# A change to a kernel

A Trainium2 kernel in Tile for eight cores. Each change is traced through the code before it is run; then its result is given, and at the end why.

## The inputs

From the reference program:

~~~python
D_MODEL = 1024
BATCH = 1
SEQ = 512
DEPTH = 1
N_MEM = 256
HG_HEADS = 4
HG_DK = 128
HG_DV = 128
ML_HEADS = 4
ML_DK = 128
ML_DV = 128
D_HG = HG_HEADS * HG_DV
D_ML = ML_HEADS * ML_DV
D_MIX = D_HG + D_ML
CHUNK = 64
ML_CONV = 4
FFN_CONV = 3
D_FF = 2816
CA_HEADS = 4
CA_DH = D_MODEL // CA_HEADS
ALPHA = (2.0 * DEPTH) ** 0.25
BETA = (8.0 * DEPTH) ** -0.25
LN_EPS = 1e-5
NEG_BIG = -1e30
IN_SIZES = (HG_HEADS * HG_DK, HG_HEADS * HG_DK, D_HG, D_HG,
            ML_HEADS * ML_DK, ML_HEADS * ML_DK, D_ML, D_ML, ML_HEADS, ML_HEADS)
IN_SPLITS = tuple(int(c) for c in np.cumsum(IN_SIZES)[:-1])
D_IN = int(sum(IN_SIZES))
FG_START = int(sum(IN_SIZES[:-1]))
kernel_name = 'hybrid_hgrn2_mlstm_deepnorm'
_first_inputs = setup_float32
_narrow_inputs = setup_float32
~~~

The reference program's inputs, by name, type and shape, before any split over the cores:

~~~text
x: bfloat16 [1, 512, 1024]
mem: bfloat16 [1, 256, 1024]
w_in: bfloat16 [1, 1024, 4104]
b_in: bfloat16 [1, 4104]
hg_lb_logits: bfloat16 [2, 512]
hg_norm_w: bfloat16 [1, 512]
ml_conv_w: bfloat16 [1, 4, 1024]
ml_conv_b: bfloat16 [1, 1024]
ml_norm_w: bfloat16 [1, 512]
w_out: bfloat16 [1, 1024, 1024]
ln1_g: bfloat16 [1, 1024]
ln1_b: bfloat16 [1, 1024]
ca_wq: bfloat16 [1, 1024, 1024]
ca_wkv: bfloat16 [1, 1024, 2048]
ca_wo: bfloat16 [1, 1024, 1024]
ln2_g: bfloat16 [1, 1024]
ln2_b: bfloat16 [1, 1024]
ffn_w_up: bfloat16 [1, 1024, 5632]
ffn_conv_w: bfloat16 [1, 3, 5632]
ffn_conv_b: bfloat16 [1, 5632]
ffn_w_down: bfloat16 [1, 2816, 1024]
ln3_g: bfloat16 [1, 1024]
ln3_b: bfloat16 [1, 1024]
~~~

## The kernel

This version passes the check below. Parts that the changes do not touch are left out, as marked.

~~~python
import concourse.bass as bass
import concourse.tile as tile
from concourse import mybir
from concourse.kernels.custom_comms import mesh
BF = mybir.dt.bfloat16
F32 = mybir.dt.float32
U16 = mybir.dt.uint16
AL = mybir.AluOpType
AF = mybir.ActivationFunctionType
AX = mybir.AxisListType
ALPHA = 2.0 ** 0.25
EPS = 1e-5
GRP = [list(range(8))]
def input_shard_spec():
    return {}
# ... lines 16 to 21 stand in the diff
    ) as pt, tc.psum_pool(name="pw", bufs=1) as pw:
        x = sb.tile([128, 4, 1024], BF, name="x")
# ... lines 24 to 48 stand in the diff
                in_=ins["w_in"][0, :, bass.ds(ty * 2048 + h * 128 + WOFF[j], 128)].rearrange("(k p) c -> p k c", p=128),
# ... lines 50 to 65 stand in the diff
        vb = sb.tile([128, 128], BF, name="vb")
        S.dma_start(out=vb[:], in_=ins["b_in"][0:1, bass.ds(ty * 2048 + 1024 + h * 128, 128)].broadcast_to([128, 128]))
        load_win(2)
        load_win(3)
        mem = sb.tile([128, 2, 1024], BF, name="mem")
        S.dma_start(out=mem[:], in_=ins["mem"][0].rearrange("(a p) d -> p a d", p=128))
        wk = sb.tile([128, 8, 128], BF, name="wk")
        wv = sb.tile([128, 8, 128], BF, name="wv")
        S.dma_start(out=wk[:], in_=ins["ca_wkv"][0, :, bass.ds(pid * 128, 128)].rearrange("(k p) c -> p k c", p=128))
        S.dma_start(out=wv[:], in_=ins["ca_wkv"][0, :, bass.ds(1024 + pid * 128, 128)].rearrange("(k p) c -> p k c", p=128))
        wout = sb.tile([128, 8, 1024], BF, name="wout")
        wq = sb.tile([128, 8, 1024], BF, name="wq")
# ... lines 78 to 111 stand in the diff
        P.memset(on128[:], 1.0 / 128)
        on1024 = sb.tile([128, 128], BF, name="on1024")
# ... lines 114 to 127 stand in the diff
            for k in range(8):
# ... lines 129 to 143 stand in the diff
                T.matmul(p[:], lhsT=win[j][:, k, 0:128], rhs=xT[:, k, :], start=k == 0, stop=k == 7)
            return p
        def proj_v(j, n):
            pp = []
            for ap in range(2):
                p = ps.tile([128, 2, n], F32, name="mm")
                for aa in range(2):
                    a = ap * 2 + aa
                    for k in range(8):
                        T.matmul(p[:, aa, :], lhsT=xT[:, k, a * 128 : (a + 1) * 128], rhs=win[j][:, k, 0:n], start=k == 0, stop=k == 7)
# ... lines 154 to 369 stand in the diff
                    T.matmul(pB[:, i:4], lhsT=onesq[:], rhs=lf[:, 0 : 4 - i], start=False, stop=i == 3, skip_group_check=True)
                Bs = sa.tile([128, 4], F32, name="Bs")
# ... lines 372 to 433 stand in the diff
                        j = jp * 2 + jj
# ... lines 435 to 461 stand in the diff
            mesh.tile_mesh_alltoall_device(tc, ya[:], y[:].rearrange("p (s r) -> p s r", s=8), replica_groups=GRP)
            kva = sl_.tile([128, 8, 512], BF, name="kva")
            mesh.tile_mesh_allgather_device(tc, kva[:], kvs[:], "R p f -> S p R f", replica_groups=GRP)
            def mm_rows(src, w):
                p = [ps.tile([128, 4, 64], F32, name="mm") for _ in range(2)]
                for kh in range(2):
                    for j in range(8):
                        for k in range(kh * 4, kh * 4 + 4):
                            T.matmul(p[j // 4][:, j % 4, :], lhsT=w[:, k, j * 128 : (j + 1) * 128], rhs=src[:, k, :],
                                     start=k == 0 and j % 4 == 0, stop=k == 7, skip_group_check=True)
                return p
            def layer_norm(p, res, gi, name, mid=None):
                z = sl_.tile([128, 8, 64], BF, name=name + "z")
                z2 = sl_.tile([128, 8, 64], BF, name=name + "z2")
                st = ps.tile([128, 2, 64], F32, name="mm")
                for hf in range(2):
                    sl = slice(hf * 4, hf * 4 + 4)
                    V.scalar_tensor_tensor(z[:, sl], res[:, sl], ALPHA, p[hf][:], op0=AL.mult, op1=AL.add)
                    A.activation(z2[:, sl], z[:, sl], AF.Square)
                    for k in range(hf * 4, hf * 4 + 4):
                        T.matmul(st[:, 0, :], lhsT=on1024[:], rhs=z[:, k, :], start=k == 0, stop=k == 7, skip_group_check=True)
                for k in range(8):
                    T.matmul(st[:, 1, :], lhsT=on1024[:], rhs=z2[:, k, :], start=k == 0, stop=k == 7, skip_group_check=True)
                msq = sl_.tile([128, 64], F32, name=name + "msq")
                A.activation(msq[:], st[:, 0, :], AF.Square)
# ... lines 487 to 489 left out
                V.tensor_tensor(var[:], st[:, 1, :], msq[:], op=AL.subtract)
# ... lines 491 to 503 left out
                for hf in range(2):
                    sl = slice(hf * 4, hf * 4 + 4)
                    V.tensor_tensor(t3[:, sl], t2[:, sl], rstd[:].unsqueeze(1).broadcast_to([128, 4, 64]), op=AL.mult)
                for hf in range(2):
                    sl = slice(hf * 4, hf * 4 + 4)
# ... lines 509 to 517 left out
            psc = [ps.tile([128, 256], F32, name="mm") for _ in range(2)]
# ... lines 519 to 521 left out
            ptp = [pt.tile([128, 2, 128], BF, name="tp") for _ in range(2)]
            pT = sl_.tile([128, 2, 2, 128], BF, name="pT")
            poa = [ps.tile([128, 4, 64], F32, name="mm") for _ in range(2)]
# ... lines 525 to 541 left out
            for hp in range(2):
                for hh in range(2):
                    hd = hp * 2 + hh
                    for j in range(2):
                        for mt in range(2):
                            T.matmul(poa[hp][:, hh * 2 + j, :], lhsT=kva[:, hd * 2 + j, 256 + mt * 128 : 384 + mt * 128],
                                     rhs=pT[:, hp, mt, hh * 64 : hh * 64 + 64], start=mt == 0, stop=mt == 1, skip_group_check=True)
                (V.tensor_copy if hp else A.copy)(oa[:, hp * 4 : hp * 4 + 4], poa[hp][:])
            x2 = layer_norm(mm_rows(oa, wo), x1, 2, "l2", mid=lambda: warm(6))
            A.preload_act_table_set("gelu_apprx_tanh_and_others")
            xg = [sl_.tile([128, 8, 256], BF, name=f"xg{i}") for i in range(2)]
            for kh in range(2):
                mesh.tile_mesh_allgather_device(tc, xg[kh][:], x2[:, kh * 4 : kh * 4 + 4].rearrange("p k r -> p (k r)"),
                                                "R p f -> S p R f", replica_groups=GRP)
            warm(10, rhs=x2[:].rearrange("p k r -> p (k r)"))
            hf_ = [sl_.tile([128, 512], BF, name=f"hffn{i}") for i in range(3)]
            groups = [(i, part) for i in range(3) for part in range(2)]
            pus, accs, gts = [], [], [None] * 3
            def up(g, kh):
                i, part = groups[g]
                w = FW[i]
                if kh == 0:
                    pus.append(ps.tile([128, 512], F32, name="mm"))
                v = xg[kh][:].rearrange("p s (k r) -> p k s r", k=4)
                for k in range(4):
                    kk = kh * 4 + k
                    T.matmul(pus[g][0:w, :], lhsT=wup[:, part, kk, i * 128 : i * 128 + w], rhs=v[:, k], start=kk == 0, stop=kk == 7,
                             skip_group_check=True)
# ... lines 570 to 576 stand in the diff
                V.scalar_tensor_tensor(acc[0:w, 2:512], pu[0:w, 0:510], pbc[0:w, r : r + 1], acc[0:w, 2:512], op0=AL.mult, op1=AL.add)
                accs.append(acc)
            def gelu(i):
                gts[i] = sl_.tile([128, 512], F32, name="gt", bufs=2)
                w = FW[i]
                A.activation(gts[i][0:w, :], accs[2 * i][0:w, :], AF.Gelu_apprx_tanh)
            def hmul(i):
                w = FW[i]
                V.tensor_tensor(hf_[i][0:w, :], gts[i][0:w, :], accs[2 * i + 1][0:w, :], op=AL.mult)
            for g in range(4):
                up(g, 0)
# ... lines 588 to 597 left out
            A.preload_act_table_set("natural_log_exp_and_others")
            pds = []
            def down(ct, i):
                w = FW[i]
                if i == 0:
                    pds.append(ps.tile([128, 512], F32, name="mm"))
                T.matmul(pds[ct][:], lhsT=wdn[0:w, i, ct * 128 : (ct + 1) * 128], rhs=hf_[i][0:w, :], start=i == 0, stop=i == 2,
                         skip_group_check=True)
# ... lines 606 to 620 left out
            pz = [ps.tile([128, 4, 64], F32, name="mm") for _ in range(2)]
# ... lines 622 to 627 left out
                pfin = pt.tile([64, 4, 128], BF, name="tp")
# ... lines 629 to 634 left out
~~~

## The check

Each version is built for the chip and then run in the instruction-level simulator with its race detector on. The run must end, and the outputs must be finite and agree with the reference within bounds. A version can fail by a data race, a semaphore race, a deadlock, NaN or inf, wrong values, a read of memory that it has not written, or a refusal by the build. The simulator fills memory that was never written with NaN and refuses most reads of bytes that still belong to an earlier tile. Tile gives a tile its slot at its first write; tiles of one tag take their slots in the order in which the code first writes them, while other ready work may be reordered; a deadlock over slots is found when the kernel is built.

## Change 1, to the kernel above

~~~diff
--- before.py
+++ after.py
@@ -16,6 +16,7 @@
 def kernel(tc, ins, outs):
     nc = tc.nc
     V, A, P, T, S = nc.vector, nc.scalar, nc.gpsimd, nc.tensor, nc.sync
+    PE_, ACT_, DVE_ = mybir.EngineType.PE, mybir.EngineType.Activation, mybir.EngineType.DVE
     out = outs[0]
     with tc.sbuf_pool(name="sb", bufs=1) as sb, tc.psum_pool(name="ps", bufs=5) as ps, tc.psum_pool(
         name="pt", bufs=2
@@ -24,25 +25,21 @@
         xv = ins["x"][0].rearrange("(a p) d -> p a d", p=128)
         for a in range(4):
             S.dma_start(out=x[:, a, :], in_=xv[:, a, :])
-        A.preload_act_table_set("natural_log_exp_and_others")
         ones = sb.tile([128, 512], BF, name="ones")
         P.memset(ones[:], 1.0)
         ident = sb.tile([128, 128], BF, name="ident")
         P.affine_select(ident[:], ones[:, 0:128], pattern=[[1, 128]], compare_op=AL.is_equal, fill=0.0, base=0, channel_multiplier=-1)
-        pa = sb.tile([32, 128], BF, name="pa")
-        V.memset(pa[:], 0.0)
-        pb = sb.tile([48, 128], BF, name="pb")
-        pbw = sb.tile([4, 2, 352], BF, name="pbw")
         scratch = pw.tile([128, 512], F32, name="scratch")
         def warm(n, rhs=None):
             for _ in range(n):
                 T.matmul(scratch[:], lhsT=ones[:, 0:128], rhs=ones[:] if rhs is None else rhs, start=True, stop=True, skip_group_check=True)
+        warm(6)
         pid = nc.partition_id()
         h = pid % 4
         ty = pid // 4
         WN = [133, 128, 128, 128]
         win = [sb.tile([128, 8, WN[j]], BF, name=f"win{j}") for j in range(4)]
-        WOFF = [512 + ty * 512, 0, 1024 - ty * 512, 1536]
+        WOFF = [512 + ty * 512, 1024 - ty * 1024, ty * 512, 1536]
         def load_win(j):
             S.dma_start(
                 out=win[j][:, :, 0:128],
@@ -50,16 +47,15 @@
             )
         load_win(0)
         A.dma_start(out=win[0][:, :, 128:133], in_=ins["w_in"][0, :, bass.ds(4096 + h, 5)].rearrange("(k p) c -> p k c", p=128))
-        P.dma_start(
+        pa = sb.tile([16, 128], BF, name="pa")
+        A.dma_start(
             out=pa[0:4, :],
             in_=ins["b_in"][0, bass.ds(ty * 2048, 2048)].rearrange("(a b) -> a b", a=4)[:, bass.ds(h * 128, 128)],
         )
-        P.dma_start(out=pa[4:6, :], in_=ins["hg_lb_logits"][:, bass.ds(h * 128, 128)])
-        P.dma_start(out=pa[6:7, :], in_=ins["hg_norm_w"][:, bass.ds(h * 128, 128)])
-        P.dma_start(out=pa[7:8, :], in_=ins["ml_norm_w"][:, bass.ds(h * 128, 128)])
-        for m in range(2):
-            P.dma_start(out=pa[8 + 4 * m : 12 + 4 * m, :], in_=ins["ml_conv_w"][0, :, bass.ds(512 * m + h * 128, 128)])
-        P.dma_start(out=pa[16:18, :], in_=ins["ml_conv_b"][0].rearrange("(m b) -> m b", m=2)[:, bass.ds(h * 128, 128)])
+        A.dma_start(out=pa[4:12, :], in_=ins["ml_conv_w"][0].rearrange("j (m b) -> (j m) b", b=512)[:, bass.ds(h * 128, 128)])
+        A.dma_start(out=pa[12:14, :], in_=ins["ml_conv_b"][0].rearrange("(m b) -> m b", m=2)[:, bass.ds(h * 128, 128)])
+        A.dma_start(out=pa[14:16, :], in_=ins["hg_lb_logits"][:, bass.ds(h * 128, 128)])
+        A.preload_act_table_set("natural_log_exp_and_others")
         load_win(1)
         gb = sb.tile([128, 5], BF, name="gb")
         S.dma_start(out=gb[:], in_=ins["b_in"][0:1, bass.ds(4096 + h, 5)].broadcast_to([128, 5]))
@@ -78,34 +74,49 @@
         wo = sb.tile([128, 8, 1024], BF, name="wo")
         def load_big(t, name):
             v = ins[name][0].rearrange("(k p) c -> p k c", p=128)
-            S.dma_start(out=t[:, 0:4], in_=v[:, 0:4])
-            S.dma_start(out=t[:, 4:8], in_=v[:, 4:8])
+            for i in range(4):
+                S.dma_start(out=t[:, i * 2 : i * 2 + 2], in_=v[:, i * 2 : i * 2 + 2])
         load_big(wout, "w_out")
         load_big(wq, "ca_wq")
         load_big(wo, "ca_wo")
         FW = [128, 128, 96]
         wup = sb.tile([128, 2, 8, 352], BF, name="wup")
-        for part in range(2):
-            S.dma_start(
-                out=wup[:, part],
-                in_=ins["ffn_w_up"][0, :, bass.ds(part * 2816 + pid * 352, 352)].rearrange("(k p) c -> p k c", p=128),
-            )
+        for kh in range(2):
+            for part in range(2):
+                S.dma_start(
+                    out=wup[:, part, kh * 4 : kh * 4 + 4],
+                    in_=ins["ffn_w_up"][0, kh * 512 : kh * 512 + 512, bass.ds(part * 2816 + pid * 352, 352)].rearrange("(k p) c -> p k c", p=128),
+                )
         wdn = sb.tile([128, 3, 1024], BF, name="wdn")
         for i in range(3):
             S.dma_start(out=wdn[0 : FW[i], i, :], in_=ins["ffn_w_down"][0, bass.ds(pid * 352 + i * 128, FW[i]), :])
+        onesq = sb.tile([128, 128], F32, name="onesq")
+        P.memset(onesq[:], 1.0)
+        identf = sb.tile([128, 128], F32, name="identf")
+        P.affine_select(identf[:], onesq[:], pattern=[[1, 128]], compare_op=AL.is_equal, fill=0.0, base=0, channel_multiplier=-1)
+        trif = sb.tile([128, 128], F32, name="trif")
+        P.affine_select(trif[:], onesq[:], pattern=[[1, 128]], compare_op=AL.is_ge, fill=0.0, base=0, channel_multiplier=-1)
+        pb = sb.tile([50, 128], BF, name="pb")
+        pbw = sb.tile([4, 2, 352], BF, name="pbw")
+        P.dma_start(out=pb[48:49, :], in_=ins["hg_norm_w"][:, bass.ds(h * 128, 128)])
+        P.dma_start(out=pb[49:50, :], in_=ins["ml_norm_w"][:, bass.ds(h * 128, 128)])
+        P.dma_start(out=pbw[0:3], in_=ins["ffn_conv_w"][0].rearrange("j (m c) -> j m c", m=2)[:, :, bass.ds(pid * 352, 352)])
+        P.dma_start(out=pbw[3:4], in_=ins["ffn_conv_b"].rearrange("o (m c) -> o m c", m=2)[:, :, bass.ds(pid * 352, 352)])
         for i, n in enumerate(["ln1_g", "ln1_b", "ln2_g", "ln2_b", "ln3_g", "ln3_b"]):
             P.dma_start(out=pb[i * 8 : i * 8 + 8, :], in_=ins[n][0].rearrange("(a b) -> a b", a=8))
-        P.dma_start(out=pbw[0:3], in_=ins["ffn_conv_w"][0].rearrange("j (m c) -> j m c", m=2)[:, :, bass.ds(pid * 352, 352)])
-        P.dma_start(out=pbw[3:4], in_=ins["ffn_conv_b"].rearrange("o (m c) -> o m c", m=2)[:, :, bass.ds(pid * 352, 352)])
-        causal = sb.tile([128, 128], BF, name="causal")
-        P.affine_select(causal[:], ones[:, 0:128], pattern=[[1, 128]], compare_op=AL.is_ge, fill=0.0, base=0, channel_multiplier=-1)
+        reset = sb.tile([128, 512], BF, name="reset")
+        P.memset(reset[:], 1.0)
+        P.memset(reset[:].rearrange("p (c t) -> p c t", t=64)[:, :, 0:1], 0.0)
+        zerof = sb.tile([128, 128], F32, name="zerof")
+        P.memset(zerof[:], 0.0)
+        cmask = sb.tile([128, 128], F32, name="cmask")
+        P.affine_select(cmask[:], zerof[:], pattern=[[1, 128]], compare_op=AL.is_ge, fill=1e30, base=0, channel_multiplier=-1)
+        negbig = sb.tile([128, 512], BF, name="negbig")
+        P.memset(negbig[:], -1e30)
         mpair = sb.tile([128, 4, 128], BF, name="mpair")
         P.affine_select(mpair[:], ones[:].rearrange("p (a b) -> p a b", a=4), pattern=[[0, 4], [1, 128]], compare_op=AL.is_ge,
                         fill=0.0, base=0, channel_multiplier=-1)
         P.memset(mpair[0:64, :, 64:128], 0.0)
-        reset = sb.tile([128, 512], BF, name="reset")
-        P.memset(reset[:], 1.0)
-        P.memset(reset[:].rearrange("p (c t) -> p c t", t=64)[:, :, 0:1], 0.0)
         onesf = sb.tile([128, 1], F32, name="onesf")
         P.memset(onesf[:], 1.0)
         on128 = sb.tile([128, 128], BF, name="on128")
@@ -114,14 +125,6 @@
         P.memset(on1024[:], 1.0 / 1024)
         epsc = sb.tile([128, 1], F32, name="epsc")
         P.memset(epsc[:], EPS)
-        negbig = sb.tile([128, 512], BF, name="negbig")
-        P.memset(negbig[:], -1e30)
-        onesq = sb.tile([128, 128], F32, name="onesq")
-        P.memset(onesq[:], 1.0)
-        identf = sb.tile([128, 128], F32, name="identf")
-        P.affine_select(identf[:], onesq[:], pattern=[[1, 128]], compare_op=AL.is_equal, fill=0.0, base=0, channel_multiplier=-1)
-        trif = sb.tile([128, 128], F32, name="trif")
-        P.affine_select(trif[:], onesq[:], pattern=[[1, 128]], compare_op=AL.is_ge, fill=0.0, base=0, channel_multiplier=-1)
         xT = sb.tile([128, 8, 512], BF, name="xT")
         for a in range(4):
             tp = pt.tile([128, 8, 128], BF, name="tp")
@@ -129,15 +132,13 @@
                 T.transpose(tp[:, k, :], x[:, a, k * 128 : (k + 1) * 128], ident[:])
             V.tensor_copy(xT[:, 0:4, a * 128 : (a + 1) * 128], tp[:, 0:4, :])
             A.copy(xT[:, 4:8, a * 128 : (a + 1) * 128], tp[:, 4:8, :])
-        xr = sb.tile([128, 8, 64], BF, name="xr")
-        V.tensor_copy(xr[:], xT[:, :, bass.ds(pid * 64, 64)])
         y = sb.tile([128, 512], BF, name="y")
         kvs = sb.tile([128, 512], BF, name="kvs")
-        pc = sb.tile([128, 32], F32, name="pc")
+        pc = sb.tile([128, 16], F32, name="pc")
         gbf = sb.tile([128, 5], F32, name="gbf")
-        pbc = sb.tile([128, 128], F32, name="pbc")
+        pbc = sb.tile([128, 74], F32, name="pbc")
         gx = [sb.tile([128, 8, 64], BF, name=f"gx{i}") for i in range(6)]
-        PE_, ACT_ = mybir.EngineType.PE, mybir.EngineType.Activation
+        xr = sb.tile([128, 8, 64], BF, name="xr")
         def proj_T(j):
             p = ps.tile([128, 512], F32, name="mm")
             for k in range(8):
@@ -154,216 +155,222 @@
                 pp.append(p)
             return pp
         def params_a():
-            pap = pt.tile([128, 32], BF, name="tp")
-            T.transpose(pap[:], pa[:], ident[0:32, 0:32])
+            pap = pt.tile([128, 16], BF, name="tp")
+            T.transpose(pap[:], pa[:], ident[0:16, 0:16])
             V.tensor_copy(pc[:], pap[:])
-            V.tensor_copy(gbf[:], gb[:])
         def params_b():
-            pbp = pt.tile([128, 128], BF, name="tp")
-            T.transpose(pbp[:, 0:48], pb[:], ident[0:48, 0:48])
+            pbp = pt.tile([128, 74], BF, name="tp")
+            T.transpose(pbp[:, 0:50], pb[:], ident[0:50, 0:50])
             for part in range(2):
                 for i in range(3):
-                    r = 48 + (part * 3 + i) * 4
+                    r = 50 + (part * 3 + i) * 4
                     T.transpose(pbp[0 : FW[i], r : r + 4], pbw[:, part, i * 128 : i * 128 + FW[i]], ident[0:4, 0:4])
-            V.tensor_copy(pbc[:, 0:56], pbp[:, 0:56])
-            V.tensor_copy(pbc[0:96, 56:60], pbp[0:96, 56:60])
-            V.tensor_copy(pbc[:, 60:68], pbp[:, 60:68])
-            V.tensor_copy(pbc[0:96, 68:72], pbp[0:96, 68:72])
+            V.tensor_copy(pbc[:, 0:58], pbp[:, 0:58])
+            V.tensor_copy(pbc[0:96, 58:62], pbp[0:96, 58:62])
+            V.tensor_copy(pbc[:, 62:70], pbp[:, 62:70])
+            V.tensor_copy(pbc[0:96, 70:74], pbp[0:96, 70:74])
             for i in range(6):
                 P.tensor_copy(gx[i][:], pbc[:, i * 8 : i * 8 + 8].unsqueeze(2).broadcast_to([128, 8, 64]))
-        def sigmoid(sa, pin, nbias, name, dt=BF):
-            e = sa.tile([128, 512], F32, name="e_" + name)
-            A.activation(e[:], pin, AF.Exp, bias=nbias, scale=-1.0)
-            V.tensor_scalar(e[:], e[:], 1e18, None, op0=AL.min)
-            return e
-        def sigmoid2(sa, e, name, dt=BF):
-            l = sa.tile([128, 512], F32, name="l_" + name)
-            A.activation(l[:], e[:], AF.Ln, bias=1.0)
-            s = sa.tile([128, 512], dt, name="s_" + name)
-            A.activation(s[:], l[:], AF.Exp, scale=-1.0)
-            return s
-        def kv_tr(memT, a):
+        def kv_tr(memT, a, engs):
             tp = pt.tile([128, 8, 128], BF, name="tp")
             for k in range(8):
                 T.transpose(tp[:, k, :], mem[:, a, k * 128 : (k + 1) * 128], ident[:])
             sl = slice(a * 128, a * 128 + 128)
-            V.tensor_copy(memT[:, 0:4, sl], tp[:, 0:4])
-            A.copy(memT[:, 4:8, sl], tp[:, 4:8])
-        def kv_mm(memT):
+            for i, e in enumerate(engs):
+                (A.copy if e == "A" else V.tensor_copy)(memT[:, i * 4 : i * 4 + 4, sl], tp[:, i * 4 : i * 4 + 4])
+        def kv_k(memT):
             p = ps.tile([128, 512], F32, name="mm")
             for k in range(8):
-                T.matmul(p[:, 0:256], lhsT=wk[:, k, :], rhs=memT[:, k, :], start=k == 0, stop=k == 7)
+                T.matmul(p[:, 0:256], lhsT=wk[:, k, :], rhs=memT[:, k, :], start=k == 0, stop=k == 7, skip_group_check=True)
+            return p
+        def kv_v(memT, p):
             for a in range(2):
                 for k in range(8):
                     T.matmul(p[:, 256 + a * 128 : 384 + a * 128], lhsT=memT[:, k, a * 128 : (a + 1) * 128], rhs=wv[:, k, :],
-                             start=k == 0, stop=k == 7)
-            return p
+                             start=k == 0, stop=k == 7, skip_group_check=True)
+        HV = [slice(0, 256), slice(256, 512)]
+        CS = [slice(0, 4), slice(4, 8)]
         with tc.If(pid < 4) as cmp:
-            with tc.sbuf_pool(name="arm", bufs=1) as sa, tc.manual_schedule(engines={PE_, ACT_}):
+            with tc.sbuf_pool(name="arm", bufs=1) as sa, tc.manual_schedule(engines={PE_, ACT_, DVE_}):
+                t512 = lambda n, dt=F32: sa.tile([128, 512], dt, name=n)
                 vblk = sa.tile([128, 4, 2, 128], BF, name="vblk")
+                at = sa.tile([128, 4, 128], BF, name="at")
                 P.memset(vblk[0:64, :, 1, :], 0.0)
                 P.memset(vblk[64:128, :, 0, :], 0.0)
-                at = sa.tile([128, 4, 128], BF, name="at")
                 P.memset(at[:], 0.0)
-                pf = proj_T(0)
                 params_a()
                 nb = sa.tile([128, 4], F32, name="nb")
                 V.tensor_scalar(nb[:], pc[:, 0:4], -1.0, None, op0=AL.mult)
                 lbt = sa.tile([128, 8], F32, name="lbt")
-                V.tensor_tensor(lbt[:, 0:1], pc[:, 5:6], pc[:, 4:5], op=AL.subtract)
-                V.tensor_tensor(lbt[:, 1:2], pc[:, 4:5], pc[:, 5:6], op=AL.subtract)
+                V.tensor_tensor(lbt[:, 0:1], pc[:, 15:16], pc[:, 14:15], op=AL.subtract)
+                V.tensor_tensor(lbt[:, 1:2], pc[:, 14:15], pc[:, 15:16], op=AL.subtract)
                 V.tensor_scalar(lbt[:, 0:2], lbt[:, 0:2], 40.0, None, op0=AL.min)
                 A.activation(lbt[:, 2:4], lbt[:, 0:2], AF.Exp)
                 A.activation(lbt[:, 4:6], lbt[:, 2:4], AF.Ln, bias=1.0)
                 A.activation(lbt[:, 0:2], lbt[:, 4:6], AF.Exp, scale=-1.0)
                 V.tensor_scalar(lbt[:, 6:7], lbt[:, 1:2], -1.0, None, op0=AL.mult)
-                ef = sigmoid(sa, pf[:], nb[:, 1:2], "f")
-                sig = sigmoid2(sa, ef, "f", F32)
-                lf = sa.tile([128, 512], F32, name="lf")
-                A.activation(lf[:], sig[:], AF.Ln, scale=lbt[:, 1:2], bias=lbt[:, 0:1])
-                kin = sa.tile([128, 512], BF, name="kin")
-                V.tensor_scalar(kin[:], sig[:], lbt[:, 6:7], lbt[:, 1:2], op0=AL.mult, op1=AL.add)
-                pq = proj_T(1)
-                eq = sigmoid(sa, pq[:], nb[:, 0:1], "q")
+                V.tensor_copy(xr[:], xT[:, :, bass.ds(pid * 64, 64)])
+                pf = proj_T(0)
+                ef, l_f, sig, lf, kin = t512("ef"), t512("l_f"), t512("sig"), t512("lf"), t512("kin", BF)
+                for sl in HV:
+                    A.activation(ef[:, sl], pf[:, sl], AF.Exp, bias=nb[:, 1:2], scale=-1.0)
+                    V.tensor_scalar(ef[:, sl], ef[:, sl], 1e18, None, op0=AL.min)
+                for sl in HV:
+                    A.activation(l_f[:, sl], ef[:, sl], AF.Ln, bias=1.0)
+                for sl in HV:
+                    A.activation(sig[:, sl], l_f[:, sl], AF.Exp, scale=-1.0)
+                    P.tensor_scalar(kin[:, sl], sig[:, sl], lbt[:, 6:7], lbt[:, 1:2], op0=AL.mult, op1=AL.add)
+                for sl in HV:
+                    A.activation(lf[:, sl], sig[:, sl], AF.Ln, scale=lbt[:, 1:2], bias=lbt[:, 0:1])
+                pvv = proj_v(1, 128)
+                vs = sa.tile([128, 4, 128], BF, name="vs")
+                for ap in range(2):
+                    cs = slice(ap * 2, ap * 2 + 2)
+                    V.tensor_tensor(vs[:, cs], pvv[ap][:], vb[:].unsqueeze(1).broadcast_to([128, 2, 128]), op=AL.add)
+                    P.tensor_copy(vblk[0:64, cs, 0, :], vs[0:64, cs])
+                    P.tensor_copy(vblk[64:128, cs, 1, :], vs[64:128, cs])
                 b = sa.tile([128, 8, 64], F32, name="b")
                 df = sa.tile([128, 8, 64], F32, name="df")
                 bf_ = b[:].rearrange("p c t -> p (c t)")
-                for hf in range(2):
-                    sl = slice(hf * 256, hf * 256 + 256)
-                    cs = slice(hf * 4, hf * 4 + 4)
+                for sl, cs in zip(HV, CS):
                     V.tensor_tensor_scan(bf_[:, sl], reset[:, sl], lf[:, sl], 0.0, op0=AL.mult, op1=AL.add)
                     V.tensor_tensor(df[:, cs], b[:, cs], b[:, cs, 31:32].broadcast_to([128, 4, 64]), op=AL.subtract)
-                sq_ = sigmoid2(sa, eq, "q")
-                qs = sa.tile([128, 512], BF, name="qs")
-                V.scalar_tensor_tensor(qs[:], pq[:], pc[:, 0:1], sq_[:], op0=AL.add, op1=AL.mult)
                 e1 = sa.tile([128, 8, 64], BF, name="e1")
                 e2 = sa.tile([128, 8, 64], BF, name="e2")
-                ke = sa.tile([128, 512], BF, name="ke")
-                qe = sa.tile([128, 512], BF, name="qe")
-                for hf in range(2):
-                    cs = slice(hf * 4, hf * 4 + 4)
-                    sl = slice(hf * 256, hf * 256 + 256)
-                    A.activation(e2[:, cs], df[:, cs], AF.Exp, scale=-1.0)
-                    A.activation(e1[:, cs], df[:, cs], AF.Exp)
-                    V.tensor_tensor(ke[:, sl], kin[:, sl], e2[:, cs].rearrange("p c t -> p (c t)"), op=AL.mult)
-                    V.tensor_tensor(qe[:, sl], qs[:, sl], e1[:, cs].rearrange("p c t -> p (c t)"), op=AL.mult)
+                ke, qe = t512("ke", BF), t512("qe", BF)
+                eq, l_q, sq_, qs = t512("eq"), t512("l_q"), t512("sq_", BF), t512("qs", BF)
+                pq = proj_T(2)
+                A.activation(e2[:, CS[0]], df[:, CS[0]], AF.Exp, scale=-1.0)
+                V.tensor_tensor(ke[:, HV[0]], kin[:, HV[0]], e2[:, CS[0]].rearrange("p c t -> p (c t)"), op=AL.mult)
+                A.activation(eq[:], pq[:], AF.Exp, bias=nb[:, 0:1], scale=-1.0)
+                A.activation(e2[:, CS[1]], df[:, CS[1]], AF.Exp, scale=-1.0)
+                V.tensor_tensor(ke[:, HV[1]], kin[:, HV[1]], e2[:, CS[1]].rearrange("p c t -> p (c t)"), op=AL.mult)
+                V.tensor_scalar(eq[:], eq[:], 1e18, None, op0=AL.min)
                 g2 = sa.tile([128, 8], F32, name="g2")
                 g1 = sa.tile([128, 8], F32, name="g1")
                 g3 = sa.tile([128, 8], F32, name="g3")
                 A.activation(g2[:], df[:, :, 63], AF.Exp)
                 A.activation(g1[:], b[:, :, 63], AF.Exp)
                 A.activation(g3[:], b[:, :, 31], AF.Exp)
-                pvv = proj_v(2, 128)
-                vs = sa.tile([128, 4, 128], BF, name="vs")
-                for ap in range(2):
-                    cs = slice(ap * 2, ap * 2 + 2)
-                    V.tensor_tensor(vs[:, cs], pvv[ap][:], vb[:].unsqueeze(1).broadcast_to([128, 2, 128]), op=AL.add)
-                    P.tensor_copy(vblk[0:64, cs, 0, :], vs[0:64, cs])
-                    P.tensor_copy(vblk[64:128, cs, 1, :], vs[64:128, cs])
                 pg = proj_T(3)
                 memT = sa.tile([128, 8, 256], BF, name="memT")
                 keT = sa.tile([128, 4, 128], BF, name="keT")
                 kvc = sa.tile([128, 8, 128], F32, name="kvc")
-                pat = ps.tile([128, 4, 128], F32, name="mm")
+                pkv = []
                 for half in range(2):
                     ktp = pt.tile([128, 2, 128], BF, name="tp")
                     for aa in range(2):
                         a = half * 2 + aa
                         T.transpose(ktp[:, aa, :], ke[:, a * 128 : (a + 1) * 128], ident[:])
                     V.tensor_copy(keT[:, half * 2 : half * 2 + 2], ktp[:])
-                    for aa in range(2):
-                        a = half * 2 + aa
-                        T.matmul(pat[:, a, :], lhsT=ke[:, a * 128 : (a + 1) * 128], rhs=qe[:, a * 128 : (a + 1) * 128], start=True, stop=True)
-                    pkv = ps.tile([128, 4, 128], F32, name="mm")
+                for half in range(2):
+                    p = ps.tile([128, 4, 128], F32, name="mm")
                     for aa in range(2):
                         pr = half * 2 + aa
-                        T.matmul(pkv[:, aa * 2 : aa * 2 + 2, :], lhsT=keT[:, pr, :], rhs=vblk[:, pr], start=True, stop=True)
-                    V.tensor_tensor(kvc[:, half * 4 : half * 4 + 4, :], pkv[:],
-                                    g2[:, half * 4 : half * 4 + 4].unsqueeze(2).broadcast_to([128, 4, 128]), op=AL.mult)
-                V.copy_predicated(at[:], mpair[:].bitcast(U16), pat[:])
-                eg = sigmoid(sa, pg[:], nb[:, 3:4], "g")
-                kv_tr(memT, 0)
-                kv_tr(memT, 1)
-                sg = sigmoid2(sa, eg, "g")
-                gw = sa.tile([128, 512], BF, name="gw")
-                gs = sa.tile([128, 512], BF, name="gs")
+                        T.matmul(p[:, aa * 2 : aa * 2 + 2, :], lhsT=keT[:, pr, :], rhs=vblk[:, pr], start=True, stop=True)
+                    V.tensor_tensor(kvc[:, CS[half], :], p[:], g2[:, CS[half]].unsqueeze(2).broadcast_to([128, 4, 128]), op=AL.mult)
+                A.activation(l_q[:], eq[:], AF.Ln, bias=1.0)
+                A.activation(sq_[:], l_q[:], AF.Exp, scale=-1.0)
+                for sl, cs in zip(HV, CS):
+                    A.activation(e1[:, cs], df[:, cs], AF.Exp)
+                kv_tr(memT, 0, "AA")
                 sst = sa.tile([128, 8, 128], F32, name="sst")
                 ssb = sa.tile([128, 8, 128], BF, name="ssb")
-                for c in range(1, 8):
-                    if c == 1:
-                        src = kvc[:, 0, :]
-                    else:
-                        prev = kvc[:, 0, :] if c == 2 else sst[:, c - 1, :]
-                        V.scalar_tensor_tensor(sst[:, c, :], prev, g1[:, c - 1 : c], kvc[:, c - 1, :], op0=AL.mult, op1=AL.add)
-                        src = sst[:, c, :]
-                    A.activation(ssb[:, c, :], src, AF.Copy, scale=g3[:, c : c + 1])
+                def rec(c):
+                    prev = kvc[:, 0, :] if c == 2 else sst[:, c - 1, :]
+                    V.scalar_tensor_tensor(sst[:, c, :], prev, g1[:, c - 1 : c], kvc[:, c - 1, :], op0=AL.mult, op1=AL.add)
+                def cast(c):
+                    A.activation(ssb[:, c, :], kvc[:, 0, :] if c == 1 else sst[:, c, :], AF.Copy, scale=g3[:, c : c + 1])
+                rec(2)
+                rec(3)
+                V.scalar_tensor_tensor(qs[:], pq[:], pc[:, 0:1], sq_[:], op0=AL.add, op1=AL.mult)
+                for sl, cs in zip(HV, CS):
+                    V.tensor_tensor(qe[:, sl], qs[:, sl], e1[:, cs].rearrange("p c t -> p (c t)"), op=AL.mult)
+                pat = ps.tile([128, 4, 128], F32, name="mm")
+                for a in range(4):
+                    T.matmul(pat[:, a, :], lhsT=ke[:, a * 128 : (a + 1) * 128], rhs=qe[:, a * 128 : (a + 1) * 128], start=True, stop=True)
+                eg, l_g, sg, gs, gw = t512("eg"), t512("l_g"), t512("sg", BF), t512("gs", BF), t512("gw", BF)
+                A.activation(eg[:], pg[:], AF.Exp, bias=nb[:, 3:4], scale=-1.0)
+                P.tensor_scalar(eg[:], eg[:], 1e18, None, op0=AL.min)
+                rec(4)
+                kv_tr(memT, 1, "AV")
+                rec(5)
+                V.copy_predicated(at[:], mpair[:].bitcast(U16), pat[:])
+                pkk = kv_k(memT)
+                kv_v(memT, pkk)
+                for c in range(1, 4):
+                    cast(c)
+                rec(6)
+                A.activation(l_g[:], eg[:], AF.Ln, bias=1.0)
+                rec(7)
+                A.activation(sg[:], l_g[:], AF.Exp, scale=-1.0)
+                for c in range(4, 8):
+                    cast(c)
+                params_b()
                 V.scalar_tensor_tensor(gs[:], pg[:], pc[:, 3:4], sg[:], op0=AL.add, op1=AL.mult)
-                V.tensor_scalar(gw[:], gs[:], pc[:, 6:7], None, op0=AL.mult)
-                pkk = kv_mm(memT)
-                V.tensor_copy(kvs[:], pkk[:])
-                params_b()
+                V.tensor_scalar(gw[:], gs[:], pbc[:, 48:49], None, op0=AL.mult)
                 po = ps.tile([128, 4, 128], F32, name="mm")
                 for a in range(4):
-                    T.matmul(po[:, a, :], lhsT=vs[:, a, :], rhs=at[:, a, :], start=True, stop=False, skip_group_check=True)
-                    for par in range(2):
-                        c = 2 * a + par
-                        if c == 0:
-                            continue
-                        T.matmul(po[:, a, par * 64 : par * 64 + 64], lhsT=ssb[:, c, :], rhs=qe[:, c * 64 : c * 64 + 64],
-                                 start=False, stop=True, skip_group_check=True)
+                    T.matmul(po[:, a, :], lhsT=vs[:, a, :], rhs=at[:, a, :], start=a == 0, stop=False, skip_group_check=True)
+                for c in range(1, 8):
+                    T.matmul(po[:, c // 2, c % 2 * 64 : c % 2 * 64 + 64], lhsT=ssb[:, c, :], rhs=qe[:, c * 64 : c * 64 + 64],
+                             start=False, stop=True, skip_group_check=True)
                 pof = po[:].rearrange("p a t -> p (a t)")
-                sq = sa.tile([128, 512], BF, name="sq")
+                sq, y1, ls, rs = t512("sq", BF), t512("y1", BF), t512("ls"), t512("rs", BF)
                 A.activation(sq[:], pof, AF.Square)
-                y1 = sa.tile([128, 512], BF, name="y1")
                 V.tensor_tensor(y1[:], pof, gw[:], op=AL.mult)
                 pss = ps.tile([128, 512], F32, name="mm")
                 T.matmul(pss[:], lhsT=on128[:], rhs=sq[:], start=True, stop=True)
-                ls = sa.tile([128, 512], F32, name="ls")
                 A.activation(ls[:], pss[:], AF.Ln, bias=epsc[:])
-                rs = sa.tile([128, 512], BF, name="rs")
+                warm(6)
                 A.activation(rs[:], ls[:], AF.Exp, scale=-0.5)
+                V.tensor_copy(kvs[:], pkk[:])
                 V.tensor_tensor(y[:], y1[:], rs[:], op=AL.mult)
         with cmp.Else():
-            with tc.sbuf_pool(name="arm", bufs=1) as sa, tc.manual_schedule(engines={PE_, ACT_}):
-                pvv = proj_v(0, 133)
+            with tc.sbuf_pool(name="arm", bufs=1) as sa, tc.manual_schedule(engines={PE_, ACT_, DVE_}):
+                t512 = lambda n, dt=F32: sa.tile([128, 512], dt, name=n)
+                v1 = sa.tile([128, 4, 129], BF, name="v1")
+                P.memset(v1[:, :, 128:129], 1.0)
+                pad = [sa.tile([128, 516], BF, name=f"pad{m}") for m in range(2)]
+                for m in range(2):
+                    P.memset(pad[m][:, 0:4], 0.0)
                 params_a()
+                V.tensor_copy(gbf[:], gb[:])
+                nbo = sa.tile([128, 1], F32, name="nbo")
+                V.tensor_scalar(nbo[:], pc[:, 3:4], -1.0, None, op0=AL.mult)
                 dg = sa.tile([128, 8, 128], BF, name="dg")
                 for j in range(8):
-                    V.tensor_scalar(dg[:, j, :], ident[:], pc[:, 8 + j : 9 + j], None, op0=AL.mult)
-                nb = sa.tile([128, 4], F32, name="nb")
-                V.tensor_scalar(nb[:, 0:1], pc[:, 3:4], -1.0, None, op0=AL.mult)
-                V.tensor_scalar(nb[:, 1:3], pc[:, 16:18], -1.0, None, op0=AL.mult)
+                    V.tensor_scalar(dg[:, j, :], ident[:], pc[:, 4 + j : 5 + j], None, op0=AL.mult)
+                V.tensor_copy(xr[:], xT[:, :, bass.ds(pid * 64, 64)])
+                pvv = proj_v(0, 133)
                 xf = sa.tile([128, 4], F32, name="xf")
                 ig = sa.tile([128, 4], F32, name="ig")
-                v1 = sa.tile([128, 4, 129], BF, name="v1")
-                P.memset(v1[:, :, 128:129], 1.0)
                 for ap in range(2):
                     cs = slice(ap * 2, ap * 2 + 2)
                     V.tensor_scalar(xf[:, cs], pvv[ap][:, :, 132], gbf[:, 4:5], None, op0=AL.add)
-                    V.tensor_scalar(ig[:, cs], pvv[ap][:, :, 128], gbf[:, 0:1], None, op0=AL.add)
                 tg = sa.tile([128, 4, 4], F32, name="tg")
                 A.activation(tg[:, 0], xf[:], AF.Abs)
                 A.activation(tg[:, 1], tg[:, 0], AF.Exp, scale=-1.0)
                 A.activation(tg[:, 2], tg[:, 1], AF.Ln, bias=1.0)
+                A.preload_act_table_set("silu_and_others")
                 V.tensor_scalar(tg[:, 3], xf[:], 0.0, None, op0=AL.min)
+                for ap in range(2):
+                    cs = slice(ap * 2, ap * 2 + 2)
+                    V.tensor_scalar(ig[:, cs], pvv[ap][:, :, 128], gbf[:, 0:1], None, op0=AL.add)
                 lf = sa.tile([128, 4], F32, name="lf")
                 V.tensor_tensor(lf[:], tg[:, 3], tg[:, 2], op=AL.subtract)
+                vt = sa.tile([128, 4, 128], F32, name="vt")
                 for ap in range(2):
                     cs = slice(ap * 2, ap * 2 + 2)
-                    V.tensor_tensor(v1[:, cs, 0:128], pvv[ap][:, :, 0:128], vb[:].unsqueeze(1).broadcast_to([128, 2, 128]), op=AL.add)
-                pads, qk = [], []
-                def pad_evac(m, pp):
-                    pad = sa.tile([128, 516], BF, name=f"pad{m}")
-                    P.memset(pad[:, 0:4], 0.0)
-                    A.activation(pad[:, 4:516], pp[:], AF.Identity, bias=pc[:, m : m + 1])
-                    pads.append(pad)
+                    V.tensor_tensor(vt[:, cs], pvv[ap][:, :, 0:128], vb[:].unsqueeze(1).broadcast_to([128, 2, 128]), op=AL.add)
+                vm = sa.tile([128, 4], F32, name="vm")
                 def conv(m):
                     pcv = ps.tile([128, 512], F32, name="mm")
                     for j in range(4):
-                        T.matmul(pcv[:], lhsT=dg[:, m * 4 + j, :], rhs=pads[m][:, 1 + j : 513 + j], start=j == 0, stop=j == 3)
+                        T.matmul(pcv[:], lhsT=dg[:, j * 2 + m, :], rhs=pad[m][:, 1 + j : 513 + j], start=j == 0, stop=j == 3)
                     return pcv
-                ppq = proj_T(1)
-                pad_evac(0, ppq)
+                pq = proj_T(1)
+                A.activation(pad[0][:, 4:516], pq[:], AF.Identity, bias=pc[:, 0:1])
                 pB = pt.tile([128, 8], F32, name="tp")
                 T.matmul(pB[:, 0:4], lhsT=trif[:], rhs=lf[:, 0:4], start=True, stop=False, skip_group_check=True)
                 for i in range(1, 4):
@@ -372,62 +379,60 @@
                 V.tensor_copy(Bs[:], pB[:, 0:4])
                 u = sa.tile([128, 4], F32, name="u")
                 V.tensor_tensor(u[:], ig[:], Bs[:], op=AL.subtract)
-                dgu = sa.tile([128, 4, 128], F32, name="dgu")
-                for i in range(4):
-                    V.tensor_scalar(dgu[:, i, :], identf[:], u[:, i : i + 1], None, op0=AL.mult)
-                ppk = proj_T(2)
-                pad_evac(1, ppk)
+                V.tensor_reduce(vm[:], vt[:], axis=AX.X, op=AL.add)
+                V.tensor_scalar(vm[:], vm[:], 1.0 / 128, None, op0=AL.mult)
+                for a in range(4):
+                    P.tensor_scalar(v1[:, a, 0:128], vt[:, a, :], vm[:, a : a + 1], None, op0=AL.subtract)
+                pk = proj_T(2)
+                A.activation(pad[1][:, 4:516], pk[:], AF.Identity, bias=pc[:, 1:2])
                 pU = ps.tile([128, 512], F32, name="mm")
                 for i in range(4):
-                    T.matmul(pU[:, i * 128 : (i + 1) * 128], lhsT=onesq[:], rhs=dgu[:, i, :], start=True, stop=True, skip_group_check=True)
-                Mx = sa.tile([128, 512], F32, name="Mx")
+                    T.matmul(pU[:, i * 128 : (i + 1) * 128], lhsT=u[:, i : i + 1].broadcast_to([128, 128]), rhs=identf[:], start=True, stop=True, skip_group_check=True)
+                Mx = t512("Mx")
                 V.tensor_tensor_scan(Mx[:], pU[:], negbig[:], -1e30, op0=AL.max, op1=AL.max)
                 pcq = conv(0)
-                eq = sigmoid(sa, pcq[:], nb[:, 1:2], "q")
+                q_, k_ = t512("q_", BF), t512("k_", BF)
+                A.activation(q_[:], pcq[:], AF.Silu, bias=pc[:, 12:13])
                 pck = conv(1)
-                ek = sigmoid(sa, pck[:], nb[:, 2:3], "k")
-                sq_ = sigmoid2(sa, eq, "q")
-                q_ = sa.tile([128, 512], BF, name="q_")
-                V.scalar_tensor_tensor(q_[:], pcq[:], pc[:, 16:17], sq_[:], op0=AL.add, op1=AL.mult)
+                A.activation(k_[:], pck[:], AF.Silu, bias=pc[:, 13:14])
+                A.preload_act_table_set("natural_log_exp_and_others")
+                po = proj_T(3)
                 W = [sa.tile([128, 512 - 128 * i], BF, name=f"W{i}") for i in range(4)]
                 wa = sa.tile([128, 4, 512], F32, name="wa")
                 for i in range(4):
                     n = 512 - 128 * i
-                    V.tensor_scalar(wa[:, i, 0:n], Mx[:, i * 128 :], u[:, i : i + 1], 0.0, op0=AL.subtract, op1=AL.max)
-                sk_ = sigmoid2(sa, ek, "k")
-                k_ = sa.tile([128, 512], BF, name="k_")
-                V.scalar_tensor_tensor(k_[:], pck[:], pc[:, 17:18], sk_[:], op0=AL.add, op1=AL.mult)
-                for i in range(4):
-                    n = 512 - 128 * i
+                    V.scalar_tensor_tensor(wa[:, i, 0:128], Mx[:, i * 128 : i * 128 + 128], u[:, i : i + 1], cmask[:], op0=AL.subtract, op1=AL.max)
+                    if i < 3:
+                        V.tensor_scalar(wa[:, i, 128:n], Mx[:, i * 128 + 128 :], u[:, i : i + 1], 0.0, op0=AL.subtract, op1=AL.max)
                     A.activation(W[i][:], wa[:, i, 0:n], AF.Exp, scale=-1.0)
-                    P.tensor_tensor(W[i][:, 0:128], W[i][:, 0:128], causal[:], op=AL.mult)
-                pgo = proj_T(3)
-                eo = sigmoid(sa, pgo[:], nb[:, 0:1], "o")
                 memT = sa.tile([128, 8, 256], BF, name="memT")
-                kv_tr(memT, 0)
+                kv_tr(memT, 0, "VV")
                 pM = pt.tile([128, 8], F32, name="tp")
                 for i in range(4):
                     T.matmul(pM[:, i : i + 1], lhsT=Mx[0:1, i * 128 : (i + 1) * 128], rhs=onesf[0:1, :], start=True, stop=True, skip_group_check=True)
+                eo, l_o, so, gw = t512("eo"), t512("l_o"), t512("so", BF), t512("gw", BF)
+                A.activation(eo[:], po[:], AF.Exp, bias=nbo[:], scale=-1.0)
+                P.tensor_scalar(eo[:], eo[:], 1e18, None, op0=AL.min)
+                pS = [ps.tile([128, 512], F32, name="mm") for _ in range(3)]
+                Sv = [pS[0][:, 0:512], pS[1][:, 0:384], pS[2][:, 0:256], pS[2][:, 256:384]]
+                Pm = []
+                for i in range(4):
+                    T.matmul(Sv[i], lhsT=k_[:, i * 128 : (i + 1) * 128], rhs=q_[:, i * 128 :], start=True, stop=True, skip_group_check=True)
+                for i in range(4):
+                    pm = sa.tile([128, 512 - 128 * i], BF, name=f"pm{i}")
+                    V.scalar_tensor_tensor(pm[:], Sv[i], 128.0 ** -0.5, W[i][:], op0=AL.mult, op1=AL.mult)
+                    Pm.append(pm)
+                kv_tr(memT, 1, "VA")
                 ms = sa.tile([128, 4], F32, name="ms")
                 V.tensor_tensor(ms[:], Bs[:], pM[:, 0:4], op=AL.add)
-                Pm = []
-                for i in range(4):
-                    n = 512 - 128 * i
-                    pS = ps.tile([128, 512], F32, name="mm")
-                    T.matmul(pS[:, 0:n], lhsT=k_[:, i * 128 : (i + 1) * 128], rhs=q_[:, i * 128 :], start=True, stop=True)
-                    pm = sa.tile([128, n], BF, name=f"pm{i}")
-                    V.scalar_tensor_tensor(pm[:], pS[:, 0:n], 128.0 ** -0.5, W[i][:], op0=AL.mult, op1=AL.mult)
-                    Pm.append(pm)
-                kv_tr(memT, 1)
-                pkk = kv_mm(memT)
-                V.tensor_copy(kvs[:], pkk[:])
-                params_b()
                 expnm = sa.tile([128, 4], F32, name="expnm")
                 A.activation(expnm[:], ms[:], AF.Exp, scale=-1.0)
-                so = sigmoid2(sa, eo, "o")
-                gw = sa.tile([128, 512], BF, name="gw")
-                V.tensor_scalar(gw[:], so[:], pc[:, 7:8], None, op0=AL.mult)
-                pns, sms, mvs = [], [], []
+                V.tensor_scalar(expnm[:], expnm[:], 1e17, None, op0=AL.min)
+                A.activation(l_o[:], eo[:], AF.Ln, bias=1.0)
+                A.activation(so[:], l_o[:], AF.Exp, scale=-1.0)
+                pkk = kv_k(memT)
+                params_b()
+                pns = []
                 for jp in range(2):
                     pn = ps.tile([128, 2, 129], F32, name="mm")
                     for jj in range(2):
@@ -435,27 +440,39 @@
                         for i in range(j + 1):
                             T.matmul(pn[:, jj, :], lhsT=Pm[i][:, (j - i) * 128 : (j - i + 1) * 128], rhs=v1[:, i, :], start=i == 0, stop=i == j)
                     pns.append(pn)
+                kv_v(memT, pkk)
+                V.tensor_scalar(gw[:], so[:], pbc[:, 49:50], None, op0=AL.mult)
+                den = sa.tile([128, 4], F32, name="den")
+                dsq = sa.tile([128, 4], F32, name="dsq")
+                ssq = sa.tile([128, 4], F32, name="ssq")
+                tot = sa.tile([128, 4], F32, name="tot")
+                lt = sa.tile([128, 4], F32, name="lt")
+                rn = sa.tile([128, 4], F32, name="rn")
+                junk = sa.tile([128, 128], BF, name="junk", bufs=2)
+                mv = sa.tile([128, 2, 2], F32, name="mv")
                 for jp in range(2):
-                    pn = pns[jp]
-                    sm = sa.tile([128, 16], F32, name=f"sm{jp}")
-                    mv = sa.tile([128, 2, 2], F32, name=f"mv{jp}")
-                    A.activation(sm[:, 14:16], pn[:, :, 128], AF.Abs)
-                    V.tensor_tensor(sm[:, 0:2], sm[:, 14:16], expnm[:, jp * 2 : jp * 2 + 2], op=AL.max)
-                    V.reciprocal(sm[:, 2:4], sm[:, 0:2])
+                    cs = slice(jp * 2, jp * 2 + 2)
+                    A.activation(den[:, cs], pns[jp][:, :, 128], AF.Abs)
+                    V.tensor_tensor(den[:, cs], den[:, cs], expnm[:, cs], op=AL.max)
+                    V.scalar_tensor_tensor(dsq[:, cs], den[:, cs], EPS, den[:, cs], op0=AL.mult, op1=AL.mult)
+                    A.activation(junk[:], pns[jp][:, 0, 0:128], AF.Square, accum_out=ssq[:, jp * 2 : jp * 2 + 1])
+                    bs = sa.tile([128, 6], F32, name=f"bs{jp}")
+                    V.bn_stats(bs[:], pns[jp][:, 1, 0:128])
+                    V.bn_aggr(mv[:, jp, :], bs[:])
+                    V.tensor_tensor(tot[:, jp * 2 + 1 : jp * 2 + 2], mv[:, jp, 1:2], dsq[:, jp * 2 + 1 : jp * 2 + 2], op=AL.add)
+                    V.scalar_tensor_tensor(tot[:, jp * 2 : jp * 2 + 1], ssq[:, jp * 2 : jp * 2 + 1], 1.0 / 128, dsq[:, jp * 2 : jp * 2 + 1], op0=AL.mult, op1=AL.add)
+                    A.activation(lt[:, cs], tot[:, cs], AF.Ln)
+                    A.activation(rn[:, cs], lt[:, cs], AF.Exp, scale=-0.5)
+                warm(4)
+                yl = sa.tile([128, 4, 128], BF, name="yl")
+                for jp in range(2):
+                    pyT = pt.tile([128, 256], BF, name="tp")
+                    A.activation(yl[:, jp * 2, :], pns[jp][:, 0, 0:128], AF.Copy, scale=rn[:, jp * 2 : jp * 2 + 1])
+                    V.tensor_scalar(yl[:, jp * 2 + 1, :], pns[jp][:, 1, 0:128], rn[:, jp * 2 + 1 : jp * 2 + 2], None, op0=AL.mult)
                     for jj in range(2):
-                        bs = sa.tile([128, 6], F32, name=f"bs{jp}{jj}")
-                        V.bn_stats(bs[:], pn[:, jj, 0:128])
-                        V.bn_aggr(mv[:, jj, :], bs[:])
-                    V.tensor_tensor(sm[:, 4:6], sm[:, 2:4], sm[:, 2:4], op=AL.mult)
-                    V.tensor_tensor(sm[:, 6:8], mv[:, :, 1], sm[:, 4:6], op=AL.mult)
-                    A.activation(sm[:, 8:10], sm[:, 6:8], AF.Ln, bias=epsc[:])
-                    A.activation(sm[:, 10:12], sm[:, 8:10], AF.Exp, scale=-0.5)
-                    V.tensor_tensor(sm[:, 12:14], sm[:, 10:12], sm[:, 2:4], op=AL.mult)
-                    yl = sa.tile([128, 2, 128], BF, name=f"yl{jp}")
-                    pyT = pt.tile([128, 256], BF, name="tp")
-                    for jj in range(2):
-                        V.tensor_scalar(yl[:, jj, :], pn[:, jj, 0:128], mv[:, jj, 0:1], sm[:, 12 + jj : 13 + jj], op0=AL.subtract, op1=AL.mult)
-                        T.transpose(pyT[:, jj * 128 : (jj + 1) * 128], yl[:, jj, :], ident[:])
+                        T.transpose(pyT[:, jj * 128 : (jj + 1) * 128], yl[:, jp * 2 + jj, :], ident[:])
+                    if jp == 0:
+                        V.tensor_copy(kvs[:], pkk[:])
                     V.tensor_tensor(y[:, jp * 256 : jp * 256 + 256], pyT[:], gw[:, jp * 256 : jp * 256 + 256], op=AL.mult)
         with tc.sbuf_pool(name="late", bufs=1) as sl_, tc.manual_schedule(engines={PE_, ACT_, mybir.EngineType.DVE}):
             ya = sl_.tile([128, 8, 64], BF, name="ya")
@@ -570,7 +587,7 @@
             def conv_ffn(g):
                 i, part = groups[g]
                 w, pu = FW[i], pus[g]
-                r = 48 + (part * 3 + i) * 4
+                r = 50 + (part * 3 + i) * 4
                 acc = sl_.tile([128, 512], F32, name=f"acc{part}", bufs=2)
                 A.activation(acc[0:w, :], pu[0:w, :], AF.Identity, scale=pbc[0:w, r + 2 : r + 3], bias=pbc[0:w, r + 3 : r + 4])
                 V.scalar_tensor_tensor(acc[0:w, 1:512], pu[0:w, 0:511], pbc[0:w, r + 1 : r + 2], acc[0:w, 1:512], op0=AL.mult, op1=AL.add)
~~~

### Trace

1. Hunks in order.
   - Setup: `DVE_` is named. The early table preload moves behind the ACT DMAs, and `warm(6)` is added on `scratch`. `WOFF` columns 1 and 2 change. `pa` goes from 32 to 16 rows, now fed from `A`.
   - Loads and constants: `load_big` and `wup` split finer. Constants are reordered, `causal` is dropped, `zerof` and `cmask` are added. `pb` has 50 rows, `pc` 16 columns, `pbc` 74. `xr` is filled inside the arms.
   - Helpers: `sigmoid`/`sigmoid2` go, `kv_mm` becomes `kv_k` and `kv_v`, and `kv_tr` takes an engine string.
   - HGRN arm: DVE joins the manual schedule, work is split in halves, and `po` uses one start.
   - mLSTM arm: Silu, a masked `wa`, centred `v1`, grouped `pS`, a new norm.
   - FFN: `r` starts at 50.

2. Do the weight columns still match the projections? For ty=0, `WOFF = [512 + ty * 512, 1024 - ty * 1024, ty * 512, 1536]` gives 512, 1024, 0, 1536: f, v, q, g by `IN_SIZES`. The arm calls `proj_T(0)` for f, `proj_v(1, 128)` for v, `proj_T(2)` for q and `proj_T(3)` for g. For ty=1 it gives 1024, 0, 512, 1536 past 2048: v, q, k, o. That arm uses `proj_v(0, 133)`, q, k, o in that order. They match.

3. Is every row of `pa` written, now that the memset is gone? Rows 0:4 bias, 4:12 conv weights, 12:14 conv bias, 14:16 lb logits: sixteen of sixteen. The conv view "j (m b) -> (j m) b" has strides 1024 and 512, which merge, so row 4+2j+m holds tap j of branch m. `dg[:, j, :]` uses `pc[:, 4 + j : 5 + j]` and `conv(m)` reads `dg[:, j * 2 + m, :]`: m=1, j=3 gives dg 7, row 11. Silu biases are columns 12 and 13. The lb differences use 15 and 14 where 5 and 4 stood. All agree.

4. `pb` rows 0:48 come from the six norms, 48 and 49 from the norm weights. `pbp` tap columns start at 50 + 4n, the last at 70 to 73. Copies 0:58, 58:62 on 96 partitions, 62:70 and 70:74 on 96 cover them without reading the unwritten partitions 96 to 127. Could two-byte transposes land wrong? The Trainium skill's PSUM page says a transpose fills aligned words in pairs; column 50 is byte 100, a multiple of 4, and counts 50 and 4 are even. `conv_ffn` uses `r = 50 + ...` too. `gw` reads column 48 or 49 after `params_b()` in both arms. Closed.

5. PSUM slots: 5 + 2 + 1 banks. HGRN "mm" tiles in order: pf, pvv0, pvv1, pq, pg, then two `p`, pat, pkk, po, pss. At the first `p`, pf and both pvv have had their readers issued, so three slots can free. At pat both `p` have been read by `kvc`. At pkk pq has been read by `qs`. At po only pg, whose last read `gs` is already issued, and pkk remain. Never more than five are live.
   mLSTM: pvv pair (read by xf, ig, vt), pq, pk, pU, pcq, pck, po each have a reader ahead of pS. `eo` reads po before the three pS. Then pkk and two pn: three live after `Pm`.

6. "tp" has two slots. In mLSTM, `kv_tr(memT, 0, "VV")` takes one, pM the other until `ms`. `kv_tr(memT, 1, "VA")` is issued before `ms` and needs the first back; its two V copies stand earlier. PE, ACT and DVE follow code order, and no line needs a result produced later in the code: `rec` precedes each `cast`, and `gs` follows `sg`. Pool, unscheduled by hand, only waits on earlier producers (`kin`, `eg` clamp, `v1`, `eo` clamp). No cycle.

7. Accumulation bits. In `po`, `start=a == 0` clears the whole bank; a=1..3 with start False find clear bits and overwrite 128 columns each; c=1..7 then add to 64-column halves. The PSUM page states exactly this for a first_mm on one bank. `kv_v` starts in the bank that holds finished K results: only bits are cleared, the data of columns 0:256 stay, and no further K matmul follows. In `pS[2]`, Sv[2] and Sv[3] are single matmuls, so the second start loses nothing.

8. Can two engines collide in a bank? ACT reads `pns[jp][:, 0, 0:128]` while DVE runs `bn_stats` on part 1 of the same tile. Tile serialises same-bank pairs within a tensor, and no semaphore is written by hand. The halves of `kv_tr` fall under the same rule.

9. Mask: `cmask` keeps 0 where column minus partition is at least 0, else 1e30. `wa` on the diagonal block is max(Mx − u, cmask), so exp(−1e30) is 0 where `causal` gave 0. For i=0 the rest is columns 128:512; for i=3 the `if` skips an empty slice. `W` is fully written before `Pm`.

10. `pU`: stationary `u` broadcast across 128 columns, moving `identf`: output[m, n] = Σ u[k]·I[k, n] = u[n], the same row as `onesq` times diag(u). Both operands are fp32 in SBUF. Is a step of 0 on the stationary operand legal? The SBUF page makes later dims plain element steps along the partition, dim 0 still steps one row, and the tensor-engine page's step range for fast weight load includes 0 and excludes fp32 anyway. No stated rule is broken.

11. New norm: `vt` includes the bias, `vm` is its mean over 128 channels, and `v1` is centred per row, so P@v has zero channel mean up to bf16 rounding. The old output (n − mean)/den · 1/sqrt(var/den² + EPS) equals n/sqrt(var + EPS·den²). `dsq` is den·EPS·den, `tot` adds Σn²/128 for part 0 and the bn variance for part 1, and `rn` = exp(−0.5 ln tot). Column 128 of `v1` stays 1, so the denominator is untouched. With `expnm` capped at 1e17, den² is 1e34 and finite. `ssq` columns 1 and 3 are neither written nor read; columns 0 and 2 are the accumulator outputs, fp32.

12. Silu replaces (x+b)·sigmoid(x+b): same function. ACT order is preload silu, two Identity, two Silu, preload the ln/exp set, then Exp; the scalar page lists Silu and says cheap functions are in every set. The exact set name `silu_and_others` is not confirmed by the Trainium skill, a small residue.

13. Pool operands: `kin`, `eg`, `eo`, `v1` and the `vblk` copies all read SBUF, so the ban on PSUM is kept. Pool's cross-core order concerns only other partitions; these are lane-wise.

14. `pad[m]` columns 0:4 are zeroed and 4:516 written; tap 0 reads 1:513, tap 3 reads 4:516. `reset`, with chunk starts 0, makes scanning in halves of 256 equal to the full scan. `xr` is copied in both arms before late code. `gbf` is written only in the mLSTM arm and, in printed lines, read only there. `wup` row kh·512 + k·128 + p lands at index kh·4 + k. `warm(6)` reads `ones` after its memset. The `scratch` result has no printed reader. New SBUF is a few KiB, with removals alongside; no sum is needed.

15. Nothing followed here reaches a failure. The riskiest new access is the `po` accumulation without its own starts, closed by `start=a == 0` ahead of all other writes to that bank; next is the centred-v norm, closed by the algebra of step 11. Remaining doubt lies with builder acceptance of the broadcast stationary operand and the Silu set name. The forecast is that the version should pass.

Verdict before the run: it passes the check (chance of passing: 83 in 100).

### Result

The version passed the check.

## Why change 1 passed

A near version read memory that it had not written, or went out of bounds:

~~~text
concourse.bass_interp.WorkerFailure: Worker process crashed during simulation: 5 (exit code 1), 6 (exit code 1), 7 (exit code 1), 8 (exit code 1)
Worker 5 raised RuntimeError: Attempt to read data for sbuf tensor xr_274 (id: 50) accessed memory that's uninitialized
(The other workers' errors are in this exception's `raised`, and on stderr.)
~~~

From that version to this one:

~~~diff
--- before.py
+++ after.py
@@ -342,4 +342,5 @@
                 for j in range(8):
                     V.tensor_scalar(dg[:, j, :], ident[:], pc[:, 4 + j : 5 + j], None, op0=AL.mult)
+                V.tensor_copy(xr[:], xT[:, :, bass.ds(pid * 64, 64)])
                 pvv = proj_v(0, 133)
                 xf = sa.tile([128, 4], F32, name="xf")
~~~

One place where this change could break was `xr`. Before the change one line ahead of the branch, `V.tensor_copy(xr[:], xT[:, :, bass.ds(pid * 64, 64)])`, filled it on every core. The change deletes that line, so each arm under `tc.If(pid < 4)` must write the buffer itself. The arm for pid below 4 does so after the `lbt` setup. The Else arm does so after the `dg` loop.

The near version differs by one added line, that copy in the Else arm. Without it, cores that take the Else arm reach the join with `xr` allocated and never written. The message reports `sbuf tensor xr_274` as uninitialized for worker 5, and workers 6, 7 and 8 also crash. Four failing workers fit pid 4 to 7, likely numbered from 1. The reading line is not printed; it likely sits in the left-out part after the join.

The rule comes from the check's own text and from the message: a version can fail by a read of memory that it has not written. A write in one arm covers only the cores that run that arm. With both copies present every core writes all of `xr[:]` before the join. Other new risks, such as `start=a == 0` in `po` and the regrouped `pS` tiles, also held in this run. The simulator pass settles nothing about the chip.

The trace in hindsight. The forecast was right. Step 14 decided it with "`xr` is copied in both arms before late code". Step 15 nevertheless ranked `po` as the riskiest access, and the near version shows the `xr` write was a real breaking point.

One step has a false statement. Step 13 says "Pool's cross-core order concerns only other partitions". Cores are counted from an operand's start partition, so partition 64 belongs to core 4 when the start is 0 and to core 0 when it is 64: two cores can serve the same 16 partitions. None of the Pool reads that step 13 lists takes bytes that Pool wrote, so none of them can read another Pool core's bytes stale.

The result settles step 12's doubt about `silu_and_others` and step 10's about the broadcast stationary operand, for build and simulator. No step rested on left-out lines.

To carry over. When a change moves a write from ahead of a branch into its arms, check that each arm writes the whole buffer before anything after the join reads it.
